# A change to a kernel

A Trainium2 kernel in Tile for eight cores. Each change is traced through the code before it is run; then its result is given, and at the end why.

## The inputs

From the reference program:

~~~python
D_MODEL = 2048
BATCH = 1
SEQ = 256
DEPTH = 1
N_META = 16
D_MIX = D_MODEL
D_SC = D_MIX // 2
D_CF = D_MIX - D_SC
SC_WIDTH = 3
CF_WIDTH = 31
D_IN = 3 * D_SC + 2 * D_CF
D_FF = 5632
FFN_RES_SCALE = 0.5
EPS = 1e-6
kernel_name = "hymba_parallel_shortconv_conformer_macaron"
_drawn_inputs = setup_float32
def setup_float32(seed: int = 0) -> dict:
    key = jax.random.key(0)
    ks = jax.random.split(key, 24)
    f32 = jnp.float32
    nrm = lambda k, shape, scale: (jax.random.normal(k, shape, f32) * scale).astype(f32)
    gain = lambda k, shape: 1.0 + 0.05 * jax.random.normal(k, shape, f32)
    L = DEPTH
    return {
        "x": jax.random.normal(ks[0], (BATCH, SEQ, D_MODEL), f32),
        "meta_tokens": nrm(ks[1], (N_META, D_MODEL), 1.0),
        "ffn1_norm": gain(ks[2], (L, D_MODEL)),
        "ffn1_w_gate": nrm(ks[3], (L, D_MODEL, D_FF), D_MODEL ** -0.5),
        "ffn1_w_up": nrm(ks[4], (L, D_MODEL, D_FF), D_MODEL ** -0.5),
        "ffn1_w_down": nrm(ks[5], (L, D_FF, D_MODEL), D_FF ** -0.5),
        "mix_norm": gain(ks[6], (L, D_MODEL)),
        "w_in": nrm(ks[7], (L, D_MODEL, D_IN), D_MODEL ** -0.5),
        "b_in": nrm(ks[8], (L, D_IN), 0.02),
        "conv_sc_w": nrm(ks[9], (L, SC_WIDTH, D_SC), SC_WIDTH ** -0.5),
        "conv_cf_w": nrm(ks[10], (L, CF_WIDTH, D_CF), CF_WIDTH ** -0.5),
        "conv_cf_b": nrm(ks[11], (L, D_CF), 0.02),
        "ln_cf_g": gain(ks[12], (L, D_CF)),
        "ln_cf_b": nrm(ks[13], (L, D_CF), 0.02),
        "w_out": nrm(ks[14], (L, D_MIX, D_MODEL), D_MIX ** -0.5),
        "ffn2_norm": gain(ks[15], (L, D_MODEL)),
        "ffn2_w_gate": nrm(ks[16], (L, D_MODEL, D_FF), D_MODEL ** -0.5),
        "ffn2_w_up": nrm(ks[17], (L, D_MODEL, D_FF), D_MODEL ** -0.5),
        "ffn2_w_down": nrm(ks[18], (L, D_FF, D_MODEL), D_FF ** -0.5),
        "final_norm": gain(ks[19], (D_MODEL,)),
    }
def setup_float32(seed=0):
    import zlib
    import numpy as np
    out = dict(_drawn_inputs(seed))
    spreads = {}
    factors = {'b_in': 2.828, 'conv_cf_b': 4.561, 'ln_cf_g': 2.959, 'ln_cf_b': 8.0, 'ffn2_norm': 3.503}
    for name, (base, spread) in spreads.items():
        noise = np.random.default_rng([zlib.crc32(name.encode()), seed]).standard_normal(out[name].shape)
        drawn = base * np.exp(spread * noise) if base else spread * noise
        out[name] = __import__('jax').numpy.asarray(drawn.astype(out[name].dtype))
    for name, factor in factors.items():
        out[name] = (out[name] * factor).astype(out[name].dtype)
    return out
def setup_inputs():
    return {k: jnp.asarray(v).astype(jnp.bfloat16) for k, v in setup_float32(0).items()}
~~~

## The kernel

This version passes the check below.

~~~python
from concourse import mybir
import concourse.bass as bass
import concourse.masks as masks
C = ("core_a", "core_b", "hbm")
G = [list(range(8))]
EPS = 1e-6
def input_shard_spec():
    col = (None, None, C)
    return {
        "x": col, "meta_tokens": (None, C), "ffn1_norm": (None, C),
        "ffn1_w_gate": col, "ffn1_w_up": col, "ffn1_w_down": col,
        "ffn2_w_gate": col, "ffn2_w_up": col, "ffn2_w_down": col,
        "w_out": col, "conv_sc_w": col, "conv_cf_w": col,
        "conv_cf_b": (None, C), "ln_cf_g": (None, C), "ln_cf_b": (None, C),
        "mix_norm": (None, C), "ffn2_norm": (None, C), "final_norm": (C,),
    }
def kernel(tc, ins, outs):
    nc = tc.nc
    bf = mybir.dt.bfloat16
    f32 = mybir.dt.float32
    AF = mybir.ActivationFunctionType
    OP = mybir.AluOpType
    ET = mybir.EngineType
    out = outs[0][:].flatten_outer_dims()
    T, TO, NM = 272, 256, 16
    V, A, P, PE, SP = nc.vector, nc.scalar, nc.gpsimd, nc.tensor, nc.sync
    ins = {k: v[:] for k, v in ins.items()}
    x = ins["x"][0]
    meta = ins["meta_tokens"]
    pid_s = nc.sync.partition_id()
    with (
        tc.sbuf_pool(name="sb", bufs=1) as sb,
        tc.sbuf_pool(name="tmp", bufs=2) as tmp,
        tc.psum_pool(name="pacc", bufs=5) as pacc,
        tc.psum_pool(name="ptp", bufs=1) as ptp,
        tc.psum_pool(name="pfin", bufs=2) as pfin,
    ):
        def st(shape, dt, name, tag=None):
            return sb.tile(shape, dt, name=name, tag=tag or name)
        def acc():
            return pacc.tile([128, 512], f32, name="acc")
        def tp(shape=(128, 512), dt=f32):
            return ptp.tile(list(shape), dt, name="tp")
        hA1 = [st([128, 8, T], bf, f"hA1_{j}") for j in range(6)]
        hA2 = [t[:, :, 0:TO] for t in hA1]
        xg1 = [st([128, 8, T], bf, f"xg1_{i}") for i in range(2)]
        xg2 = [t[:, :, 0:TO] for t in xg1]
        fin = [st([128, 8, 130], f32, f"fin_{i}") for i in range(2)]
        yA = [t[:, :, 0:TO // 2].bitcast(bf) for t in fin]
        stA = [st([128, 8, 4], f32, f"st_{i}") for i in range(4)]
        shared = [t[:] for t in hA1 + xg1 + fin + stA]
        with (
            tc.collective(replica_groups=G, shared_outs=shared, sems=27) as cc,
            tc.manual_schedule(engines={ET.PE, ET.SP, ET.DVE, ET.Activation, ET.Pool}),
        ):
            sems = list(cc.sems)
            def gather(dst, src, pattern="R p f -> S p R f"):
                s = sems.pop(0)
                inc = cc.remote_dma_broadcast_einops(dst, src, remote_sem=s, repeat=pattern)
                cc.wait_inc(s, inc, acquire=[dst])
            hist = []
            def dep(d, on):
                tc.add_manual_dep(
                    d.ins, on.ins.name,
                    mybir.DependencyInfo(mybir.DependencyClass.Sync, mybir.DependencyReason.DATA),
                    reason="pace")
            def wl(o, i, us=1.0, after=None):
                d = nc.sync.dma_start(out=o, in_=i)
                if after is not None:
                    dep(d, after)
                ahead = 0.0
                for prev, c in reversed(hist):
                    if ahead >= 2.4:
                        dep(d, prev)
                        break
                    ahead += c
                hist.append((d, us))
            xn = st([128, 2, 256], bf, "xn")
            xm = st([16, 256], bf, "xm")
            vA = st([2, 128], bf, "vA")
            vB = st([45, 128], bf, "vB")
            row = lambda n: ins[n].rearrange("o (k p) -> (o k) p", p=128)
            nc.sync.dma_start(out=xn[:], in_=x.rearrange("(t p) d -> p t d", p=128))
            nc.scalar.dma_start(out=vA[:], in_=row("ffn1_norm"))
            nc.scalar.dma_start(out=xm[:], in_=meta)
            def gu_load(pref, tagA):
                g = ins[pref + "_w_gate"][0].rearrange("(k p) f -> p k f", p=128)
                u = ins[pref + "_w_up"][0].rearrange("(k p) f -> p k f", p=128)
                gA = st([128, 16, 320], bf, pref + "gA", tagA + "g")
                uA = st([128, 16, 320], bf, pref + "uA", tagA + "u")
                gB = st([128, 16, 384], bf, pref + "gB", "gB") if pref == "ffn1" else None
                uB = st([128, 16, 384], bf, pref + "uB", "uB") if pref == "ffn1" else None
                return g, u, gA, uA, gB, uB
            W1 = gu_load("ffn1", "A1")
            def ldA(W, a, b, after=None):
                g, u, gA, uA, _, _ = W
                wl(gA[:, a:b], g[:, a:b, 0:320], 0.98, after)
                wl(uA[:, a:b], u[:, a:b, 0:320], 0.98, after)
            def ldB(W, a, b, after=None):
                g, u, _, _, gB, uB = W
                wl(gB[:, a:b], g[:, a:b, 320:704], 1.2, after)
                wl(uB[:, a:b], u[:, a:b, 320:704], 1.2, after)
            wl(W1[2][:, 0:2], W1[0][:, 0:2, 0:320], 0.5)
            wl(W1[2][:, 2:4], W1[0][:, 2:4, 0:320], 0.5)
            wl(W1[3][:, 0:4], W1[1][:, 0:4, 0:320], 0.98)
            mh = st([128, 4], f32, "mh")
            V.memset(mh[:], -0.5)
            jk = tmp.tile([128, 256], bf, name="jk")
            A.activation(jk[:, 0:4], mh[:], AF.Silu)
            A.dma_start(out=vB[0:2, :], in_=row("mix_norm"))
            A.dma_start(out=vB[2:4, :], in_=row("ffn2_norm"))
            A.dma_start(out=vB[9:40, :], in_=ins["conv_cf_w"][0])
            A.dma_start(out=vB[40:43, :], in_=ins["conv_sc_w"][0])
            A.dma_start(out=vB[43:44, :], in_=ins["ln_cf_g"])
            A.dma_start(out=vB[44:45, :], in_=ins["ln_cf_b"])
            bv = ins["b_in"].rearrange("o (g c) -> (o g) c", g=5)
            nc.sync.dma_start(out=vB[4:9, :], in_=bv[:, bass.ds(pid_s * 128, 128)])
            def down_load(pref):
                wd = ins[pref + "_w_down"][0].rearrange("(R f) c -> R f c", R=8)
                d = [st([128, 4, 256], bf, f"{pref}d0", "d0")]
                d += [st([128, 8, 256], bf, f"{pref}d{j + 1}", f"d{j + 1}") for j in range(5)]
                hv = wd[:, 0:64].rearrange("(k e) f c -> e f k c", e=2)
                wl(d[0][0:64], hv[0], 0.4)
                wl(d[0][64:128], hv[1], 0.4)
                for j in range(5):
                    v = wd[:, 64 + 128 * j:192 + 128 * j].rearrange("R p c -> p R c")
                    wl(d[j + 1][:, 0:4], v[:, 0:4], 0.8)
                    wl(d[j + 1][:, 4:8], v[:, 4:8], 0.8)
                return d
            idb = st([128, 128], bf, "idb")
            masks.make_identity(nc, idb[:])
            idf = st([128, 128], f32, "idf")
            masks.make_identity(nc, idf[:])
            onesf = st([128, 128], f32, "onesf")
            V.memset(onesf[:], 1.0)
            onesc = st([128, 1], bf, "onesc")
            V.memset(onesc[:], 1.0)
            onesb = st([1, 128], bf, "onesb")
            V.memset(onesb[:], 1.0)
            own = [st([128, 3], f32, f"own_{i}") for i in range(3)]
            for o in own:
                V.memset(o[:], 0.0)
            zp = st([128, 32 + T], bf, "zp")
            V.memset(zp[:, 0:32], 0.0)
            def powr(o):
                P.tensor_tensor(o, o, mh[:, 0:o.shape[1]], op=OP.pow)
            wz = st([128, T], bf, "wz")
            V.memset(wz[:], 0.0)
            wu = acc()
            def busy(n):
                for _ in range(n):
                    PE.matmul(wu[:, 0:T], wz[:, 0:128], wz[:], start=True, stop=True)
            busy(8)
            t = tp((128, 2), bf)
            PE.transpose(t[:], vA[:], idb[0:2, 0:2])
            g1c = st([128, 2], f32, "g1c")
            V.tensor_copy(g1c[:], t[:])
            xres = st([128, 2, T], f32, "xres")
            tt = []
            for i in range(2):
                t = pfin.tile([128, T], bf, name="pf")
                for h in range(2):
                    PE.transpose(t[:, 16 + 128 * h:144 + 128 * h], xn[:, h, i * 128:(i + 1) * 128], idb[:])
                PE.transpose(t[:, 0:16], xm[:, i * 128:(i + 1) * 128], idb[0:16, 0:16])
                xs = tmp.tile([128, T], bf, name="xs")
                last = V.tensor_scalar(xs[:], t[:], g1c[:, i:i + 1], None, op0=OP.mult)
                gather(xg1[i][:], xs[:])
                tt.append(t)
            busy(18)
            for h in range(2):
                A.activation(jk[:], xn[:, h, :], AF.Square, scale=2048 ** -0.5, accum_out=own[0][:, h:h + 1])
            A.activation(jk[0:16], xm[:], AF.Square, scale=2048 ** -0.5, accum_out=own[0][0:16, 2:3])
            V.tensor_scalar(own[0][:], own[0][:], EPS / 8, None, op0=OP.add)
            gather(stA[0][:, :, 0:3], own[0][:])
            wm1 = st([128, 16, 128], bf, "wmix1")
            wm2 = st([128, 16, 128], bf, "wmix2")
            def mixcopy(W, wm, a, b):
                V.tensor_copy(wm[:, a:b, 0:64], W[2][:, a:b, 0:64])
                V.tensor_copy(wm[:, a:b, 64:128], W[3][:, a:b, 0:64])
            vc = st([128, 45], f32, "vc")
            xresg = st([128, 2, T], f32, "xresg")
            hg = st([128, 2], f32, "hg")
            hb = st([128, 1], f32, "hb")
            id2 = st([128, 128], f32, "id2")
            dgc = st([128, 34, 128], bf, "dgc")
            def small_vectors():
                for i in range(2):
                    V.tensor_copy(xres[:, i, :], tt[i][:])
                t = tp((128, 45), bf)
                PE.transpose(t[:], vB[:], idb[0:45, 0:45])
                V.tensor_copy(vc[:], t[:])
                for i in range(2):
                    V.tensor_scalar(xresg[:, i, :], xres[:, i, :], vc[:, i:i + 1], None, op0=OP.mult)
                V.tensor_scalar(hg[:], vc[:, 0:2], 0.5, None, op0=OP.mult)
                V.tensor_scalar(hb[:], vc[:, 8:9], 0.5, None, op0=OP.mult)
                V.tensor_scalar(id2[:], idf[:], 2.0, None, op0=OP.mult)
                for k in range(16, 34):
                    A.activation(dgc[:, k, :], idb[:], AF.Copy, scale=vc[:, 9 + k:10 + k])
            wl(W1[2][:, 4:8], W1[0][:, 4:8, 0:320], 0.98)
            wl(W1[3][:, 4:8], W1[1][:, 4:8, 0:320], 0.98, last)
            for q in range(2, 4):
                ldA(W1, 4 * q, 4 * q + 4)
            for q in range(4):
                ldB(W1, 4 * q, 4 * q + 4)
            D1 = down_load("ffn1")
            Wi = st([128, 5, 2, 8, 128], bf, "Wi")
            wiv = ins["w_in"][0].rearrange("(r i p) (g c) -> p g i r c", i=2, p=128, g=5)
            def ldWi(order, after=None):
                for g, i in order:
                    wl(Wi[:, g, i], wiv[:, g, i, :, bass.ds(pid_s * 128, 128)], 1.46, after)
            ldWi(((3, 0), (4, 0), (3, 1)))
            bcf = st([1, 128], bf, "bcf")
            nc.sync.dma_start(out=bcf[:], in_=ins["conv_cf_b"])
            Wo = st([128, 16, 256], bf, "Wo")
            wov = ins["w_out"][0].rearrange("(k p) c -> p k c", p=128)
            W2 = gu_load("ffn2", "A2")
            CH = ((128, 0), (128, 128), (16, 256))
            CH2 = CH[:2]
            def stat_mm(t, src, chunks, m):
                for c in (0, 2, 1) if len(chunks) == 3 else (0, 1):
                    n, c0 = chunks[c]
                    PE.matmul(t[0:n, c:c + 1], src[:, m, c0:c0 + n], onesc[:], start=m == 0 and c == 0,
                              stop=m == 1 and c == 1)
            def stat_send(t, chunks, o, dst):
                si = V.tensor_scalar(o[:, 0:2], t[:, 0:2], EPS / 8, None, op0=OP.add)
                if len(chunks) > 2:
                    si = V.tensor_scalar(o[0:16, 2:3], t[0:16, 2:3], EPS / 8, None, op0=OP.add)
                nch = len(chunks)
                gather(dst[:, :, 0:nch], o[:, 0:nch])
                return si
            def stat_sum(src, chunks, name):
                nch = len(chunks)
                rr = tmp.tile([128, 4], f32, name="rr")
                V.reduce_sum(rr[:, 0:nch], src[:, :, 0:nch].rearrange("p r c -> p c r"), axis=mybir.AxisListType.X)
                powr(rr[:, 0:nch])
                t = tp()
                n_all = sum(n for n, _ in chunks)
                for c, (n, c0) in enumerate(chunks):
                    dg = st([128, 128], f32, f"{name}dg{c}", f"dg{c}")
                    V.tensor_scalar(dg[0:n, 0:n], idf[0:n, 0:n], rr[0:n, c:c + 1], None, op0=OP.mult)
                    PE.matmul(t[:, c0:c0 + n], onesf[0:n, :], dg[0:n, 0:n], start=True, stop=True)
                rb = st([128, n_all], f32, name, "rb")
                V.tensor_copy(rb[:], t[:, 0:n_all])
                return rb
            def silu(o, v):
                A.activation(o, v, AF.Silu)
            def half_out(a, rb, n, hA):
                tg = tmp.tile([128, T], f32, name="tg")
                V.tensor_tensor(tg[0:64, 0:n], a[0:64, 0:n], rb[0:64, 0:n], op=OP.mult)
                tu = tmp.tile([128, T], bf, name="tu")
                V.tensor_tensor(tu[0:64, 0:n], a[64:128, 0:n], rb[64:128, 0:n], op=OP.mult)
                sg = tmp.tile([128, T], bf, name="sg")
                silu(sg[0:64, 0:n], tg[0:64, 0:n])
                hh = tmp.tile([128, T], bf, name="hh")
                V.tensor_tensor(hh[0:64, 0:n], sg[0:64, 0:n], tu[0:64, 0:n], op=OP.mult)
                gather(hA[0][0:64], hh[0:64, 0:n])
            def half_move(hA):
                V.tensor_copy(hA[0][64:128, 0:8:2, :], hA[0][0:64, 1:8:2, :])
            def pair_out(ag, au, rb, n, dst):
                tg = tmp.tile([128, T], f32, name="tg")
                V.tensor_tensor(tg[:, 0:n], ag[:, 0:n], rb[:, 0:n], op=OP.mult)
                tu = tmp.tile([128, T], bf, name="tu")
                V.tensor_tensor(tu[:, 0:n], au[:, 0:n], rb[:, 0:n], op=OP.mult)
                sg = tmp.tile([128, T], bf, name="sg")
                silu(sg[:, 0:n], tg[:, 0:n])
                hh = tmp.tile([128, T], bf, name="hh")
                V.tensor_tensor(hh[:, 0:n], sg[:, 0:n], tu[:, 0:n], op=OP.mult)
                gather(dst[:], hh[:, 0:n])
            def lhsA(W, wm, m, k):
                if m == 0:
                    return wm[:, k, :]
                j, s = divmod(m - 1, 2)
                return W[2 + s][:, k, 64 + 128 * j:192 + 128 * j]
            korder = list(range(0, 16, 2)) + list(range(1, 16, 2))
            def gate_up(W, wm, xg, n, hA, mid, rbf, first):
                accG = [acc() for _ in range(5)]
                def mmG(m, ks):
                    for k in ks:
                        PE.matmul(accG[m][:, 0:n], lhsA(W, wm, m, k), xg[k % 2][:, k // 2, :],
                                  start=k == 0, stop=k == 15)
                if first:
                    plan = ((0, 2), (1, 3), range(4, 8), range(8, 12), range(12, 16))
                    copies = {0: (0, 4), 2: (4, 8), 3: (8, 16)}
                else:
                    plan = ((0, 2), (4, 6), (1, 3), (5, 7), range(8, 12), range(12, 16))
                    copies = {0: (0, 4), 1: (4, 8), 4: (8, 16)}
                for q, ks in enumerate(plan):
                    if q in copies:
                        k0, k1 = copies[q]
                        for k in range(k0, k1, 4):
                            mixcopy(W, wm, k, k + 4)
                    for m in (1, 3, 2, 4, 0) if first and q < len(plan) - 1 else range(5):
                        mmG(m, ks)
                    mid(q)
                    if q == (3 if first else 4):
                        rb = rbf()
                half_out(accG[0], rb, n, hA)
                for j in range(2):
                    pair_out(accG[1 + 2 * j], accG[2 + 2 * j], rb, n, hA[1 + j])
                if first:
                    for k in range(16):
                        V.tensor_scalar(dgc[:, k, :], idb[:], vc[:, 9 + k:10 + k], None, op0=OP.mult)
                groups = ((0, 1), (2,))
                for js in groups:
                    ab = {j: (acc(), acc()) for j in js}
                    step = 4 if len(js) > 1 else 16
                    for k0 in range(0, 16, step):
                        for j in js:
                            for s in range(2):
                                for k in range(k0, k0 + step):
                                    PE.matmul(ab[j][s][:, 0:n], W[4 + s][:, k, 128 * j:128 * j + 128],
                                              xg[k % 2][:, k // 2, :], start=k == 0, stop=k == 15)
                    if js[0] == 2:
                        half_move(hA)
                    for j in js:
                        pair_out(*ab[j], rb, n, hA[3 + j])
            gate_up(W1, wm1, xg1, T, hA1, lambda q: small_vectors() if q == 1 else None,
                    lambda: stat_sum(stA[0], ((128, 16), (128, 144), (16, 0)), "rb1"), True)
            kt = ([(1, r) for r in range(8)] + [(0, q) for q in range(4)] + [(j, r) for j in range(2, 6) for r in range(8)])
            def hop(hA, j, r):
                return hA[0][:, 2 * r, :] if j == 0 else hA[j][:, r, :]
            accD = [acc(), acc()]
            def mmD(m, q):
                j, r = kt[q]
                PE.matmul(accD[m][:, 0:T], D1[j][:, r, 128 * m:128 * m + 128], hop(hA1, j, r),
                          start=q == 0, stop=q == 43)
            for q in range(12):
                mmD(0, q)
                mmD(1, q)
            x1 = st([128, 2, T], f32, "x1")
            x1g = st([128, 2, T], f32, "x1g")
            sq = st([128, 2, T], bf, "sq")
            tst = tp()
            for m in range(2):
                for q in range(12, 44):
                    mmD(m, q)
                    if m == 1 and q == 30:
                        stat_mm(tst, sq, CH, 0)
                xs = tmp.tile([128, T], bf, name="xs")
                xsi = V.scalar_tensor_tensor(xs[:], accD[m][:, 0:T], hg[:, m:m + 1], xresg[:, m, :],
                                       op0=OP.mult, op1=OP.add)
                gather(xg1[m][:], xs[:])
                if m == 0:
                    ldWi(((4, 1),), xsi)
                V.scalar_tensor_tensor(x1[:, m, :], accD[m][:, 0:T], 0.5, xres[:, m, :],
                                       op0=OP.mult, op1=OP.add)
                A.activation(sq[:, m, :], x1[:, m, :], AF.Square, scale=2048 ** -0.5)
                V.tensor_scalar(x1g[:, m, :], x1[:, m, :], vc[:, 2 + m:3 + m], None, op0=OP.mult)
            accW = dict((m, acc()) for m in (3, 4, 1, 2, 0))
            def mmW(m, i, rs=range(8)):
                c0 = (16, 14, 14, 0, 0)[m]
                for r in rs:
                    PE.matmul(accW[m][:, c0:T], Wi[:, m, i, r, :], xg1[i][:, r, c0:T],
                              start=i == 0 and r == 0, stop=i == 1 and r == 7)
            mmW(3, 0)
            stat_mm(tst, sq, CH, 1)
            si = stat_send(tst, CH, own[1], stA[1])
            ldWi(((1, 0), (2, 0), (1, 1), (2, 1), (0, 0), (0, 1)), si)
            wl(Wo[:, 0:4], wov[:, 0:4], 0.8)
            wl(Wo[:, 4:8], wov[:, 4:8], 0.8)
            wl(Wo[:, 8:12], wov[:, 8:12], 0.8)
            mmW(4, 0)
            mmW(4, 1)
            rr = tmp.tile([128, 4], f32, name="rr")
            V.reduce_sum(rr[:, 0:3], stA[1][:, :, 0:3].rearrange("p r c -> p c r"), axis=mybir.AxisListType.X)
            powr(rr[:, 0:3])
            trb = tp()
            rb2 = st([128, T], f32, "rb2", "rb")
            for c in (2, 0, 1):
                n, c0 = CH[c]
                dg = st([128, 128], f32, f"rb2dg{c}", f"dg{c}")
                V.tensor_scalar(dg[0:n, 0:n], idf[0:n, 0:n], rr[0:n, c:c + 1], None, op0=OP.mult)
                PE.matmul(trb[:, c0:c0 + n], onesf[0:n, :], dg[0:n, 0:n], start=True, stop=True)
            mmW(3, 1)
            gv = st([128, T], f32, "gv")
            av = st([128, T], f32, "av", "xresg")
            for z0, z1 in ((0, 144), (144, T)):
                V.tensor_copy(rb2[:, z0:z1], trb[:, z0:z1])
                V.tensor_tensor(gv[:, z0:z1], accW[4][:, z0:z1], rb2[:, z0:z1], op=OP.mult)
                A.activation(gv[:, z0:z1], gv[:, z0:z1], AF.Tanh, bias=hb[:], scale=0.5)
                V.tensor_tensor(av[:, z0:z1], accW[3][:, z0:z1], rb2[:, z0:z1], op=OP.mult)
                V.tensor_scalar(gv[:, z0:z1], gv[:, z0:z1], 0.5, 0.5, op0=OP.mult, op1=OP.add)
                V.scalar_tensor_tensor(zp[:, 32 + z0:32 + z1], av[:, z0:z1], vc[:, 7:8], gv[:, z0:z1],
                                       op0=OP.add, op1=OP.mult)
            mmW(1, 0)
            lnp = st([128, 4], f32, "lnp")
            pzs = [acc(), acc()]
            for c in range(2):
                pz = pzs[c]
                for k in range(31):
                    PE.matmul(pz[:, 0:128], zp[:, 18 + k + 128 * c:146 + k + 128 * c], dgc[:, k, :],
                              start=k == 0, stop=False)
                PE.matmul(pz[:, 0:128], onesb[:], bcf[:], start=False, stop=True)
                A.activation(jk[:, 0:128], pz[:, 0:128], AF.Square, scale=1.0 / 32, accum_out=lnp[:, 2 + c:3 + c])
                lni = A.activation(jk[:, 128:256], pz[:, 0:128], AF.Copy, scale=1.0 / 1024, accum_out=lnp[:, c:c + 1])
            gather(stA[2][:], lnp[:])
            wl(Wo[:, 12:16], wov[:, 12:16], 0.8, lni)
            ldA(W2, 0, 4, lni)
            mmW(1, 1)
            mmW(2, 0)
            mmW(2, 1)
            ls = st([128, 4], f32, "ls")
            V.reduce_sum(ls[:], stA[2][:].rearrange("p r c -> p c r"), axis=mybir.AxisListType.X)
            vr = st([128, 2], f32, "vr")
            V.tensor_tensor(vr[:], ls[:, 0:2], ls[:, 0:2], op=OP.mult)
            V.tensor_tensor(vr[:], ls[:, 2:4], vr[:], op=OP.subtract)
            V.tensor_scalar(vr[:], vr[:], 0.0, EPS, op0=OP.max, op1=OP.add)
            powr(vr[:])
            cv = st([128, T], f32, "cv")
            V.tensor_tensor(cv[:, 14:T], accW[1][:, 14:T], rb2[:, 14:T], op=OP.mult)
            zn = st([128, 2, 128], bf, "zn")
            t = tp((128, TO), bf)
            yc = st([128, TO], bf, "yc")
            nb = st([128, 1], f32, "nb")
            V.tensor_scalar(nb[:], ls[:, 1:2], vr[:, 1:2], -1.0, op0=OP.mult, op1=OP.mult)
            V.tensor_scalar(zn[:, 0, :], pzs[0][:, 0:128], ls[:, 0:1], vr[:, 0:1], op0=OP.subtract, op1=OP.mult)
            A.activation(zn[:, 1, :], pzs[1][:, 0:128], AF.Identity, scale=vr[:, 1:2], bias=nb[:])
            mmW(0, 0)
            for c in range(2):
                PE.transpose(t[:, 128 * c:128 * c + 128], zn[:, c, :], idb[:])
            yci = A.activation(yc[:], t[:], AF.Silu, scale=vc[:, 43:44], bias=vc[:, 44:45])
            gather(yA[1], yc[:])
            vv = st([128, T], f32, "vv")
            V.tensor_tensor(vv[:, 14:T], accW[2][:, 14:T], rb2[:, 14:T], op=OP.mult)
            V.tensor_scalar(vv[:, 14:T], vv[:, 14:T], vc[:, 6:7], None, op0=OP.add)
            cvv = st([128, T], bf, "cvv")
            V.scalar_tensor_tensor(cvv[:, 14:T], cv[:, 14:T], vc[:, 5:6], vv[:, 14:T], op0=OP.add, op1=OP.mult)
            mmW(0, 1)
            ps = acc()
            for k in range(3):
                PE.matmul(ps[:, 0:TO], dgc[:, 31 + k, :], cvv[:, 14 + k:14 + k + TO], start=k == 0, stop=k == 2)
            bvv = st([128, TO], f32, "bvv", "cv")
            V.tensor_tensor(bvv[:], accW[0][:, 16:T], rb2[:, 16:T], op=OP.mult)
            ys = st([128, TO], bf, "ys")
            ysi = V.scalar_tensor_tensor(ys[:], bvv[:], vc[:, 4:5], ps[:, 0:TO], op0=OP.add, op1=OP.mult)
            gather(yA[0], ys[:])
            ldA(W2, 4, 8, ysi)
            wl(W2[2][:, 8:12], W2[0][:, 8:12, 0:320], 0.98)
            wl(W2[3][:, 8:12], W2[1][:, 8:12, 0:320], 0.98)
            accO = [acc(), acc()]
            def mmO(m, i):
                for r in range(8):
                    PE.matmul(accO[m][:, 0:TO], Wo[:, 8 * i + r, 128 * m:128 * m + 128], yA[i][:, r, :],
                              start=i == 1 and r == 0, stop=i == 0 and r == 7)
            mmO(0, 1)
            mmO(1, 1)
            x2 = st([128, 2, TO], f32, "x2", "xres")
            sq2 = st([128, 2, TO], bf, "sq2", "sq")
            tst = tp()
            for m in range(2):
                mmO(m, 0)
                xs = tmp.tile([128, T], bf, name="xs")
                xsi = V.scalar_tensor_tensor(xs[:, 0:TO], accO[m][:, 0:TO], vc[:, 2 + m:3 + m], x1g[:, m, 16:T],
                                       op0=OP.mult, op1=OP.add)
                gather(xg2[m][:], xs[:, 0:TO])
                V.tensor_tensor(x2[:, m, :], accO[m][:, 0:TO], x1[:, m, 16:T], op=OP.add)
                A.activation(sq2[:, m, :], x2[:, m, :], AF.Square, scale=2048 ** -0.5)
            gB2 = st([128, 16, 384], bf, "ffn2gB", "gB")
            uB2 = st([128, 16, 384], bf, "ffn2uB", "uB")
            W2 = W2[:4] + (gB2, uB2)
            ldA(W2, 12, 16, xsi)
            for q in range(4):
                ldB(W2, 4 * q, 4 * q + 4)
            pf = [pfin.tile([128, 512], f32, name="pf") for _ in range(2)]
            def residual(i):
                for h in range(2 - i):
                    PE.matmul(pf[h][:, 128 * i:128 * i + 128], x2[:, i, 128 * h:128 * h + 128], id2[:],
                              start=i == 0, stop=False)
            residual(0)
            def mid2(q):
                if q:
                    return
                stat_mm(tst, sq2, CH2, 0)
                stat_mm(tst, sq2, CH2, 1)
                stat_send(tst, CH2, own[2], stA[3])
                residual(1)
            gate_up(W2, wm2, xg2, TO, hA2, mid2,
                    lambda: stat_sum(stA[3], CH2, "rb3"), False)
            gfb = st([128, 256], bf, "gfb")
            nc.sync.dma_start(out=gfb[:], in_=ins["final_norm"].unsqueeze(0).to_broadcast([128, 256]))
            D2 = down_load("ffn2")
            def down(h, c0, c1, a):
                for q, (j, r) in enumerate(kt):
                    PE.matmul(a, hop(hA2, j, r)[:, 128 * h:128 * h + 128], D2[j][:, r, c0:c1],
                              start=False, stop=q == 43)
            fo = [st([128, 130], f32, f"fo{h}") for h in range(2)]
            jk2 = st([128, 256], bf, "jk2")
            fs = st([128, 3], f32, "fs")
            def down_out(h, c0, c1, a, col, n):
                V.scalar_tensor_tensor(fo[h][:, c0 // 2:c1 // 2].bitcast(bf), a, 0.5, gfb[:, c0:c1],
                                       op0=OP.mult, op1=OP.mult)
                A.activation(jk2[:, c0:c1], a, AF.Square, scale=0.5 * 2048 ** -0.5, accum_out=fs[:, n:n + 1])
                V.tensor_scalar(fo[h][:, col:col + 1], fs[:, n:n + 1], EPS / (8 if h == 0 else 16), None, op0=OP.add)
            down(0, 0, 256, pf[0][:, 0:256])
            down_out(0, 0, 256, pf[0][:, 0:256], 128, 0)
            gather(fin[0][:, :, 0:129], fo[0][:, 0:129])
            down(1, 0, 128, pf[1][:, 0:128])
            down_out(1, 0, 128, pf[1][:, 0:128], 128, 1)
            gather(fin[1][:, :, 0:64], fo[1][:, 0:64])
            pl = acc()[:, 0:128]
            PE.matmul(pl, x2[:, 1, 128:256], id2[:], start=True, stop=False)
            down(1, 128, 256, pl)
            down_out(1, 128, 256, pl, 129, 2)
            gather(fin[1][:, :, 64:130], fo[1][:, 64:130])
            oo = st([128, 2, 2048], bf, "oo", "Wo")
            for h in range(2):
                rs = tmp.tile([128, 1], f32, name="rs")
                V.reduce_sum(rs[:], fin[h][:, :, 128:129 + h], axis=mybir.AxisListType.XY)
                powr(rs[:])
                ov = oo[:, h, :].rearrange("p (r c) -> p r c", r=8)
                src = [fin[h][:, r0:r1, 0:128].bitcast(bf) for r0, r1 in ((0, 3), (3, 6), (6, 8))]
                V.tensor_scalar(ov[:, 0:3], src[0], rs[:], None, op0=OP.mult)
                A.activation(ov[:, 6:8], src[2], AF.Copy, scale=rs[:])
                V.tensor_scalar(ov[:, 3:6], src[1], rs[:], None, op0=OP.mult)
                for e, c0, c1 in ((nc.sync, 0, 768), (nc.scalar, 1536, 2048), (nc.sync, 768, 1536)):
                    e.dma_start(out=out[128 * h:128 * h + 128, c0:c1], in_=oo[:, h, c0:c1])
~~~

## The check

Each version is built for the chip and then run in the instruction-level simulator with its race detector on. The run must end, and the outputs must be finite and agree with the reference within bounds. A version can fail by a data race, a semaphore race, a deadlock, NaN or inf, wrong values, a read of memory that it has not written, or a refusal by the build. The simulator fills memory that was never written with NaN and refuses most reads of bytes that still belong to an earlier tile. Tile gives a tile its slot at its first write; tiles of one tag take their slots in the order in which the code first writes them, while other ready work may be reordered; a deadlock over slots is found when the kernel is built.

## Change 1, to the kernel above

~~~diff
--- before.py
+++ after.py
@@ -289,11 +289,12 @@
                         k0, k1 = copies[q]
                         for k in range(k0, k1, 4):
                             mixcopy(W, wm, k, k + 4)
-                    for m in (1, 3, 2, 4, 0) if first and q < len(plan) - 1 else range(5):
+                    last = q == len(plan) - 1
+                    for m in (1, 3, 2, 4, 0) if first and not last else range(5):
                         mmG(m, ks)
+                        if last and m == 1:
+                            rb = rbf()
                     mid(q)
-                    if q == (3 if first else 4):
-                        rb = rbf()
                 half_out(accG[0], rb, n, hA)
                 for j in range(2):
                     pair_out(accG[1 + 2 * j], accG[2 + 2 * j], rb, n, hA[1 + j])
@@ -370,12 +371,14 @@
                 n, c0 = CH[c]
                 dg = st([128, 128], f32, f"rb2dg{c}", f"dg{c}")
                 V.tensor_scalar(dg[0:n, 0:n], idf[0:n, 0:n], rr[0:n, c:c + 1], None, op0=OP.mult)
-                PE.matmul(trb[:, c0:c0 + n], onesf[0:n, :], dg[0:n, 0:n], start=True, stop=True)
-            mmW(3, 1)
+                if c == 1:
+                    mmW(3, 1)
+                to = accW[0] if c == 1 else trb
+                PE.matmul(to[:, c0:c0 + n], onesf[0:n, :], dg[0:n, 0:n], start=True, stop=True)
             gv = st([128, T], f32, "gv")
             av = st([128, T], f32, "av", "xresg")
             for z0, z1 in ((0, 144), (144, T)):
-                V.tensor_copy(rb2[:, z0:z1], trb[:, z0:z1])
+                V.tensor_copy(rb2[:, z0:z1], (accW[0] if z0 else trb)[:, z0:z1])
                 V.tensor_tensor(gv[:, z0:z1], accW[4][:, z0:z1], rb2[:, z0:z1], op=OP.mult)
                 A.activation(gv[:, z0:z1], gv[:, z0:z1], AF.Tanh, bias=hb[:], scale=0.5)
                 V.tensor_tensor(av[:, z0:z1], accW[3][:, z0:z1], rb2[:, z0:z1], op=OP.mult)
@@ -436,7 +439,6 @@
             gather(yA[0], ys[:])
             ldA(W2, 4, 8, ysi)
             wl(W2[2][:, 8:12], W2[0][:, 8:12, 0:320], 0.98)
-            wl(W2[3][:, 8:12], W2[1][:, 8:12, 0:320], 0.98)
             accO = [acc(), acc()]
             def mmO(m, i):
                 for r in range(8):
@@ -458,7 +460,8 @@
             gB2 = st([128, 16, 384], bf, "ffn2gB", "gB")
             uB2 = st([128, 16, 384], bf, "ffn2uB", "uB")
             W2 = W2[:4] + (gB2, uB2)
-            ldA(W2, 12, 16, xsi)
+            wl(W2[3][:, 8:12], W2[1][:, 8:12, 0:320], 0.98, xsi)
+            ldA(W2, 12, 16)
             for q in range(4):
                 ldB(W2, 4 * q, 4 * q + 4)
             pf = [pfin.tile([128, 512], f32, name="pf") for _ in range(2)]
@@ -479,8 +482,9 @@
             gfb = st([128, 256], bf, "gfb")
             nc.sync.dma_start(out=gfb[:], in_=ins["final_norm"].unsqueeze(0).to_broadcast([128, 256]))
             D2 = down_load("ffn2")
-            def down(h, c0, c1, a):
-                for q, (j, r) in enumerate(kt):
+            def down(h, c0, c1, a, qs=range(44)):
+                for q in qs:
+                    j, r = kt[q]
                     PE.matmul(a, hop(hA2, j, r)[:, 128 * h:128 * h + 128], D2[j][:, r, c0:c1],
                               start=False, stop=q == 43)
             fo = [st([128, 130], f32, f"fo{h}") for h in range(2)]
@@ -491,10 +495,12 @@
                                        op0=OP.mult, op1=OP.mult)
                 A.activation(jk2[:, c0:c1], a, AF.Square, scale=0.5 * 2048 ** -0.5, accum_out=fs[:, n:n + 1])
                 V.tensor_scalar(fo[h][:, col:col + 1], fs[:, n:n + 1], EPS / (8 if h == 0 else 16), None, op0=OP.add)
-            down(0, 0, 256, pf[0][:, 0:256])
+            down(0, 0, 256, pf[0][:, 0:256], range(36))
+            down(1, 0, 128, pf[1][:, 0:128], range(20))
+            down(0, 0, 256, pf[0][:, 0:256], range(36, 44))
             down_out(0, 0, 256, pf[0][:, 0:256], 128, 0)
             gather(fin[0][:, :, 0:129], fo[0][:, 0:129])
-            down(1, 0, 128, pf[1][:, 0:128])
+            down(1, 0, 128, pf[1][:, 0:128], range(20, 44))
             down_out(1, 0, 128, pf[1][:, 0:128], 128, 1)
             gather(fin[1][:, :, 0:64], fo[1][:, 0:64])
             pl = acc()[:, 0:128]
~~~

### Trace

1. Hunks in order.
   - (a) `gate_up`: a local `last` is added, and `rb = rbf()` moves from after `mid(q)` at q=3 (first) or q=4 (second) to the last q, after m==1. It touches `ptp` (one slot) and tags `dg0..2` and `rb`.
   - (b) The rb2 loop: `mmW(3, 1)` moves in before the c==1 matmul, and that matmul's target becomes `accW[0]`.
   - (c) The copy source becomes `(accW[0] if z0 else trb)[:, z0:z1]`.
   - (d), (e) The load of `W2[3][:, 8:12]` moves after `xsi`, and `ldA(W2, 12, 16)` loses its `after`.
   - (f) `down` gains `qs`.
   - (g) The two `down` calls are interleaved: 0..35 on pf[0], 0..19 on pf[1], 36..43 on pf[0], then 20..43 on pf[1].

2. Hunk (a), names. Does the new `last` disturb the outer `last = V.tensor_scalar(xs[:], ...)`? It is assigned inside `gate_up`, so it is local there. The outer one is used by `wl(W1[3][:, 4:8], ..., last)` in `kernel` itself, before the call. The name is safe.

3. Hunk (a), order. In the first call `plan` has 5 entries, so q=4 is last, m runs 0..4, and `rbf()` follows mmG(1, 12..15). In the second call `plan` has 6 entries and q=5 is last. `rb` is therefore always bound before `half_out(accG[0], rb, n, hA)`.
   - `ptp` slot: `small_vectors` at q==1 takes `tp((128, 45), bf)`, whose last reader is `V.tensor_copy(vc[:], t[:])`, issued before `stat_sum`. In the second call `tst` is read by `stat_send` inside `mid2(0)`, long before.
   - PE at the `stat_sum` matmul depends on DVE `dg`, which depends on Pool `powr`, which depends on the stA gather. That gather needs only `own`, sent earlier. DVE's last mixcopy, at q=3 or q=4, precedes and needs only loads. There is no cycle, and tag `rb` is still written in the order rb1, rb2, rb3.

4. Hunk (b), by hand. `CH = ((128, 0), (128, 128), (16, 256))` and the loop is `for c in (2, 0, 1)`.
   - c=2: n=16, c0=256, `to = trb`, writes trb[:, 256:272].
   - c=0: n=128, c0=0, `to = trb`, writes trb[:, 0:128].
   - c=1: n=128, c0=128, `mmW(3, 1)` runs, then `to = accW[0]`, writes accW[0][:, 128:256].

   So trb holds 0:128 and 256:272. Its columns 128:256 get no write under that name. accW[0] holds only 128:256.

5. Hunk (c), by hand. The pairs are `((0, 144), (144, T))` with T=272.
   - First trip: z0=0, source trb[:, 0:144]. The columns written there are 0:128, so 128:144 is in question.
   - Second trip: z0=144, source accW[0][:, 144:272]. The columns written there are 144:256, so 256:272 is in question.

   Could the chunk layout instead be that of `stat_sum`'s first call, `((128, 16), (128, 144), (16, 0))`, where the split at 144 coincides with a chunk edge? The changed loop says `n, c0 = CH[c]`, and `CH` is the one with 0, 128, 256. Under that layout the split at 144 cuts through chunk 1, so each copy needs two chunks that now lie in different banks.

6. Does any other line write trb[:, 128:144]? `trb = tp()` is a fresh tile, and its only writer is the loop's `PE.matmul(to[...])`. Nothing else writes it. A matmul's output is confined to its columns; as the Trainium skill's PSUM page has it, `first_mm` clears only bits of the bank and leaves bytes it does not write with their old data. So `start=True` on 0:128 does not define 128:144.

7. What lies in those bytes? `ptp` has one slot, one bank. The earlier `tp` tile from `stat_sum` for rb1 filled columns 0:272 of f32, and `tst` later wrote only columns 0:2 over all partitions and column 2 over 16. So trb[:, 128:144] physically carries an earlier tile's data. The simulator refuses most reads of bytes that still belong to an earlier tile. Had the bytes been untouched they would be NaN; either way the cause is a read without a write.

8. Does accW[0] write anything at 256:272 before the second copy? `mmW(0, 0)` comes after the zn activation, far later on PE. Its first write is now the c==1 matmul, so 256:272 belongs to the former occupant of that `pacc` slot. Earlier accs such as accG and accD were 272 wide and did fill 256:272. This is a second fault of the same kind, met later on DVE.

9. Slots of `pacc` (5). First writes are now accW[3], accW[4], accW[0], accW[1], pzs[0], then pzs[1], accW[2], ps. pzs[1] needs the slot of accW[3] or accW[4], whose last readers are the av and gv multiplies; DVE reaches these before it writes zp, which the pz matmuls read anyway. accW[2] takes the other. `ps` can take accW[1] after `cv`, or accW[0] after `bvv`, which needs only `mmW(0, 1)`, ahead of ps on PE. No deadlock shows. Reuse of accW[0] by `mmW(0, 0)` begins with start=True after the DVE copy, an overlap that Tile orders.

10. Hunks (d), (e). The `W2[3][:, 8:12]` load still precedes the second `gate_up`, and `xsi` depends on no later SP load: `accO` needs Wo and yA, loaded and sent earlier. `ldA(W2, 12, 16)` follows it on the same queue. These bytes are loaded once, and Tile orders the reads.

11. Hunks (f), (g). kt has 8+4+32=44 entries; 36..43 is j=5 and 0..19 ends with j=2. pf[0] takes 0..35 then 36..43, and pf[1] 0..19 then 20..43: every index once. pf[0] and pf[1] are separate tiles, so separate banks, and both were opened by `residual(0)` with start=True. `stop=q == 43` still falls on each last matmul. pl keeps the default `range(44)`. Interleaving is harmless.

12. Weighing. Hunks (a) and (d) to (g) hold. The fault is in (b) with (c): the first `V.tensor_copy(rb2[:, 0:144], trb[:, 0:144])` reads trb[:, 128:144], which no instruction writes, on every schedule; the accW[0][:, 256:272] read follows. The refusal of such a read is expected before any NaN or wrong value can reach an output, so the forecast is a read of unwritten or foreign bytes. A NaN report is the weaker alternative.

Verdict before the run: it reads memory that it has not written, or goes out of bounds (chance of passing: 3 in 100).

### Result

The version read memory that it had not written, or went out of bounds.

~~~text
concourse.bass_interp.WorkerFailure: Worker process crashed during simulation: 1 (exit code 1), 2 (exit code 1), 3 (exit code 1), 4 (exit code 1), 5 (exit code 1), 6 (exit code 1), 7 (exit code 1), 8 (exit code 1)
Worker 1 raised RuntimeError: Attempt to read data for psum tensor tp_759 (id: 26) accessed memory that's potentially conflicting with
- tp_396 (line 43, id: 11)
(The other workers' errors are in this exception's `raised`, and on stderr.)
~~~

## Trying a fix

Steps 5 to 7 found this: tp_759 (id 26) is likely trb, and tp_396 (id 11) an earlier tp tile under its unwritten 128:144. Step 8's read falls too if the chunks meet at 144; editing CH keeps both banks and both copies, while CH2 keeps 0 and 128.

~~~diff
--- before.py
+++ after.py
@@ -215,6 +215,6 @@
             wov = ins["w_out"][0].rearrange("(k p) c -> p k c", p=128)
             W2 = gu_load("ffn2", "A2")
-            CH = ((128, 0), (128, 128), (16, 256))
-            CH2 = CH[:2]
+            CH = ((128, 16), (128, 144), (16, 0))
+            CH2 = ((128, 0), (128, 128))
             def stat_mm(t, src, chunks, m):
                 for c in (0, 2, 1) if len(chunks) == 3 else (0, 1):
~~~

Chunks 2 and 0 now fill trb[:, 0:144] and chunk 1 fills accW[0][:, 144:272], exactly what the two copies read. stat_mm takes its columns from the same tuple, so each statistic keeps its token; CH2 is unchanged in value. The remaining risk is what the first read hid: the earlier slot of accW[0], its reuse by mmW(0, 0), and the interleaved down calls. Each was recounted without a conflict, so a pass is likely. Chance of passing: 90 in 100.

The patched version passed the check.

The run confirms that both copies now read only written columns in the simulator; the patched version was not run on a chip. The patch cures the fault and gives up neither the second bank nor an overlap. Copies split at 128 and 256, each reading from the tile that received its columns, would also serve, but columns 128:144 would then wait behind `mmW(3, 1)`. The moved loads and the interleaved `down` calls passed only together with the rest, so no run proves them alone.

## Why change 1 failed

The deciding rule comes from the check's wording and the refusal: for most reads, a tile may be read only where it has been written. Before the change all three chunks went to trb, which covered 0:272, so a split at 144 could cut through a chunk unharmed.

On a chip the failing version would be harmed (not run): the PSUM page says bytes a matmul does not write keep their old data, so rb2 would take stale factors for 16 tokens from trb and for 16 more from accW[0].

The trace in hindsight. Step 5 decided it, laying the split at 144 against chunk edges 0, 128 and 256; steps 6 and 7 closed the other writers and looked beneath. The message names an earlier `tp` tile, though not which one; that it is the tile of rb1 rests on that being the earlier `tp` tile that reached those columns. The second fault, of step 8, does not appear in the message shown; the patched version lacks it, since c=1 there writes 144:272. That the build gave a program settles the slot-deadlock doubt of step 9, and the patched version, with the same moved loads and interleaved `down` calls, supports steps 10 and 11 in the simulator.

To carry over. When a change spreads the chunks of one PSUM tile over two tiles, write down which columns each tile now receives and compare them with every slice read from it; each slice must lie within the columns that its own tile received.
